# Two-layer trunk with differential, gated-linear and memory attention plus convolutional FFN

A Trainium2 kernel in Tile, and a series of changes to it. Each change is traced through the code, then its result is given.

The kernel runs a differential-attention layer and a gated-linear-attention layer over 512 tokens, each with memory attention and a convolutional gated FFN. The large weights arrive by DMA in the order of `plan`, and each of these matrices is split into high and low parts so that three PE products stand for one. PE instructions keep program order; projection units wait in the `Filler` queue and are popped between attention steps by `fill`, `need` and `flush`. Most work tiles share the tag `xs` with 40 slots, while `mm`, `lg`, `tp` and `sm` have two PSUM banks each. The framework places the waits between engines and frees a tile's slot after its last accessor.

## The inputs

The reference program's inputs, by name, type and shape:

~~~text
x: float32 [1, 512, 1024]
mem: float32 [1, 256, 1024]
rel_bias: float32 [32, 6]
attn_norm: float32 [2, 1024]
ffn_norm: float32 [2, 1024]
mem_norm: float32 [2, 1024]
w_in_diff: float32 [1, 1024, 2560]
diff_qk_norm: float32 [1, 2, 64]
diff_lambda: float32 [1, 4, 64]
diff_out_norm: float32 [1, 128]
w_in_gla: float32 [1, 1024, 2576]
gla_gate_w: float32 [1, 16, 384]
gla_gate_b: float32 [1, 384]
gla_out_norm: float32 [1, 192]
w_mem_kv: float32 [2, 1024, 512]
mem_qk_norm: float32 [2, 2, 64]
w_out: float32 [2, 1024, 1024]
w_up: float32 [2, 1024, 5632]
conv_w: float32 [2, 3, 5632]
conv_b: float32 [2, 5632]
w_down: float32 [2, 2816, 1024]
~~~

## The kernel

This version passes the check below.

~~~python
import math
from collections import deque
from contextlib import ExitStack
import concourse.bass as bass
import concourse.tile as tile
from concourse import mybir
from concourse._compat import with_exitstack
F32 = mybir.dt.float32
F32R = mybir.dt.float32r
I32 = mybir.dt.int32
AF = mybir.ActivationFunctionType
ALU = mybir.AluOpType
AX = mybir.AxisListType
PSUM = bass.MemoryType.PSUM
DRAM = bass.MemoryType.DRAM
D = 1024
S = 512
KT = D // 128
NB = S // 128
MEM = 256
DFF = 2816
NJ = 2 * DFF // 128
EPS = 1e-6
LAM_INIT = 0.8 - 0.6 * math.exp(-0.3 * 0)
WTILE = 1024
HALVES = (6, 5)
XS = 40
WB = 5
class Filler:
    def __init__(self):
        self.q = deque()
        self.credit = 0.0
    def add(self, cost, fn):
        self.q.append((cost, fn))
    def mark(self, name):
        self.q.append((0.0, name))
    def _pop(self):
        cost, fn = self.q.popleft()
        if isinstance(fn, str):
            return fn
        fn()
        self.credit -= cost
        return None
    def fill(self, us):
        self.credit = min(self.credit, 0.0) + us
        while self.q and (self.credit > 0 or isinstance(self.q[0][1], str)):
            self._pop()
    def need(self, name):
        if any(fn == name for _, fn in self.q):
            while self._pop() != name:
                pass
    def flush(self):
        while self.q:
            self._pop()
        self.credit = 0.0
@with_exitstack
def trunk(ctx, tc, x, mem, rel_bias, attn_norm, ffn_norm, mem_norm, w_in_diff, diff_qk_norm,
          diff_lambda, diff_out_norm, w_in_gla, gla_gate_w, gla_gate_b, gla_out_norm, w_mem_kv,
          mem_qk_norm, w_out, w_up, conv_w, conv_b, w_down, consts, onehot, out):
    nc = tc.nc
    mm = nc.tensor.matmul
    V, A, G = nc.vector, nc.scalar, nc.gpsimd
    perm = ctx.enter_context(tc.tile_pool(name="perm", bufs=1))
    xs = ctx.enter_context(tc.tile_pool(name="xs", bufs=1))
    wp = ctx.enter_context(tc.tile_pool(name="wp", bufs=2))
    cp = ctx.enter_context(tc.tile_pool(name="cp", bufs=4))
    ps = ctx.enter_context(tc.tile_pool(name="ps", bufs=2, space=PSUM))
    dr = ctx.enter_context(tc.tile_pool(name="dr", bufs=1, space=DRAM))
    ctx.enter_context(tc.manual_schedule(engines={mybir.EngineType.PE}))
    def bank(tag):
        return ps.tile([128, 512], F32, name=f"ps_{tag}", tag=tag)
    def xtile():
        return xs.tile([128, S], F32, name="xt", tag="xs", bufs=XS)
    def split_tiles(pool=None, tag="xs", bufs=XS):
        pool = pool or xs
        return (pool.tile([128, S], F32R, name=tag + "h", tag=tag, bufs=bufs),
                pool.tile([128, S], F32R, name=tag + "l", tag=tag, bufs=bufs))
    def small(name, bufs=None):
        return cp.tile([128, 16], F32, name=name, tag=name, bufs=bufs)
    def blk(b, w=128):
        return slice(w * b, w * b + w)
    C = perm.tile([128, 768], F32, name="C")
    ident, U, BEU = C[:, 0:128], C[:, 128:256], C[:, 256:384]
    MP, MF = C[:, 384:512].bitcast(I32), C[:, 512:640].bitcast(I32)
    ones = C[:, 640:768]
    A.dma_start(C, consts)
    eps = perm.tile([128, 1], F32, name="eps")
    V.memset(eps, EPS)
    def transpose(dst, src):
        n = src.shape[0]
        nc.tensor.transpose(dst, src, ident[:n, :n])
    def tables(name):
        tc.keep_in_program_order(A.preload_act_table_set(name))
    def newton(v, y, t):
        V.tensor_mul(t, y, y)
        V.scalar_tensor_tensor(t, t, -0.5, v, op0=ALU.mult, op1=ALU.mult)
        V.scalar_tensor_tensor(y, t, 1.5, y, op0=ALU.add, op1=ALU.mult)
    def rsqrt(src, n, inv, on_dve=False, y=None):
        v, t = small("rs_v")[:, :n], small("rs_t")[:, :n]
        y = small("rs_y")[:, :n] if y is None else y
        V.tensor_scalar(v, src, inv, EPS, op0=ALU.mult, op1=ALU.add)
        if on_dve:
            V.tensor_scalar(t.bitcast(I32), v.bitcast(I32), 1, None, op0=ALU.logical_shift_right)
            V.tensor_scalar(y.bitcast(I32), t.bitcast(I32), -1.0, 1597463007.0, op0=ALU.mult, op1=ALU.add)
            newton(v, y, t)
            newton(v, y, t)
        else:
            A.activation(y, src, AF.Ln, scale=inv, bias=eps)
            A.activation(y, y, AF.Exp, scale=-0.5)
        newton(v, y, t)
        return y
    plan, made = [], []
    K8 = tuple(range(KT))
    PASS = ((0, 1, 2, 6, 7), (3, 4, 5))
    def piece(key, src, ks, *ranges):
        plan.append((key, src, ks, ranges))
    for l in range(2):
        piece(("kv", l), w_mem_kv[l], K8, (0, 512))
    for l in range(2):
        if l == 0:
            w = w_in_diff[0]
            piece(("qk", 0), w, K8, (0, 256), (768, 1024))
            piece(("vm", 0), w, K8, (1536, 1792), (2304, 2560))
            piece(("qk", 1), w, K8, (256, 512), (1024, 1280))
            piece(("v", 1), w, K8, (1792, 2304))
            piece(("qk", 2), w, K8, (512, 768), (1280, 1536))
        else:
            w = w_in_gla[0]
            piece(("gm", 1), w, K8, (2304, 2576))
            for c in range(5):
                piece(("g", c), w, K8, (512 * c, min(512 * c + 512, 2304)))
        for i, ks in enumerate(PASS):
            for c in range(4):
                piece(("o", l, i, c), w_out[l], ks, (256 * c, 256 * c + 256))
        base = 0
        for nq in HALVES:
            for q in range(base, base + nq):
                piece(("ua", l, q), w_up[l], K8, (256 * q, 256 * q + 256))
                piece(("ug", l, q), w_up[l], K8, (DFF + 256 * q, DFF + 256 * q + 256))
            for c in range(4):
                piece(("dn", l, base, c), w_down[l], tuple(range(2 * base, 2 * base + 2 * nq)),
                      (256 * c, 256 * c + 256))
            base += nq
    def make_piece():
        key, src, ks, ranges = plan[len(made)]
        src = src.rearrange("(k p) n -> p k n", p=128)
        w = sum(b - a for a, b in ranges)
        step = WTILE // w
        parts = []
        for i in range(0, len(ks), step):
            kk = ks[i:i + step]
            n = len(kk)
            raw, = (wp.tile([128, WTILE], F32, name="raw", tag="raw", bufs=3)[:, :n * w].rearrange(
                "p (k n) -> p k n", k=n),)
            hi, lo = (wp.tile([128, WTILE], F32R, name=t, tag=t, bufs=WB)[:, :n * w].rearrange(
                "p (k n) -> p k n", k=n) for t in ("whi", "wlo"))
            at = 0
            for c0, c1 in ranges:
                j = 0
                while j < n:
                    e = j + 1
                    while e < n and kk[e] == kk[e - 1] + 1:
                        e += 1
                    nc.sync.dma_start(raw[:, j:e, at:at + c1 - c0], src[:, kk[j]:kk[j] + e - j, c0:c1])
                    j = e
                at += c1 - c0
            A.copy(hi, raw)
            V.tensor_sub(lo, raw, hi.bitcast(F32))
            parts += [(hi[:, j], lo[:, j]) for j in range(n)]
        made.append(parts)
    used = [0]
    def weights(key):
        i = used[0]
        assert plan[i][0] == key, (plan[i][0], key)
        while len(made) < min(i + 2, len(plan)):
            make_piece()
        used[0] += 1
        parts, made[i] = made[i], None
        return parts
    def split(hi, lo, src, gain):
        A.activation(hi, src, AF.Copy, scale=gain)
        V.scalar_tensor_tensor(lo, src, gain, hi.bitcast(F32), op0=ALU.mult, op1=ALU.subtract)
    F = Filler()
    def gemm(sh, sl, nb, key, w, evac, hook=None):
        got, open_ = [], {}
        def unit(b, k0, k1):
            if not got:
                got.extend(weights(key))
            if k0 == 0:
                open_[b] = bank("mm")[:, :w]
            p = open_[b]
            for k in range(k0, k1):
                hi, lo = got[k]
                mm(p, sh[k][:, blk(b)], hi, start=k == 0, stop=False)
                mm(p, sh[k][:, blk(b)], lo, start=False, stop=False)
                mm(p, sl[k][:, blk(b)], hi, start=False, stop=k == KT - 1)
            if k1 == KT:
                if hook is not None and b == 0:
                    hook()
                evac(b, open_.pop(b))
        for b in range(nb):
            for k in range(0, KT, 2):
                F.add(6 * w / 2370.0, lambda b=b, k=k: unit(b, k, k + 2))
    def product(p, parts, n, pairs, ids=None):
        for i in range(len(parts)) if ids is None else ids:
            (hi, lo), (bh, bl) = parts[i], pairs[i]
            mm(p, hi[:, blk(n)], bh, start=i == 0, stop=False)
            mm(p, hi[:, blk(n)], bl, start=False, stop=False)
            mm(p, lo[:, blk(n)], bh, start=False, stop=i == len(parts) - 1)
    xT = [None] * KT
    xh, xl = [None] * KT, [None] * KT
    xres = dr.tile([KT, 128, S], F32, name="xres")
    bias_d = dr.tile([6, 128, 640], F32, name="bias_d")
    cols_a = perm.tile([128, 32], F32, name="cols_a")
    cols = perm.tile([128, 32], F32, name="cols")
    cv = [perm.tile([128, 4, NJ], F32, name=f"cv{l}") for l in range(2)]
    gw = perm.tile([17, 384], F32, name="gw")
    nlam = perm.tile([128, 1], F32, name="nlam")
    kmT = [perm.tile([128, 2, MEM], F32, name=f"kmT{l}") for l in range(2)]
    vm = [perm.tile([128, 2, MEM], F32, name=f"vm{l}") for l in range(2)]
    r_x = perm.tile([128, 3, 4], F32, name="r_x")
    r_mem = perm.tile([128, 2], F32, name="r_mem")
    def col(i, t=cols):
        return t[:, i:i + 1]
    c_attn = lambda l, k: col(8 * l + k, cols_a)
    c_mem = lambda l, k: col(16 + 8 * l + k, cols_a)
    c_ffn = lambda l, k: col(8 * l + k)
    c_dq, c_dk = col(16), col(17)
    c_mq = lambda l: col(18 + 2 * l)
    c_mk = lambda l: col(19 + 2 * l)
    c_do = col(22)
    c_go = lambda t: col(23 + t)
    def group_norm(pool, y, nb, ng, d, on_dve=False):
        ss = small("ss")
        for b in range(0, nb, 2):
            sq = xtile()[:, :2 * ng * d]
            A.activation(sq, y[:, b:b + 2].rearrange("p b n -> p (b n)"), AF.Square)
            V.reduce_sum(ss[:, b * ng:(b + 2) * ng], sq.rearrange("p (g d) -> p g d", d=d), axis=AX.X)
        r = rsqrt(ss[:, :nb * ng], nb * ng, 1.0 / d, on_dve)
        yv = y.rearrange("p b (g d) -> p (b g) d", d=d)
        V.tensor_mul(yv, yv, r.unsqueeze(2).to_broadcast([128, nb * ng, d]))
    tables("natural_log_exp_and_others")
    with tc.tile_pool(name="ini", bufs=1) as ip:
        rows_a = ip.tile([32, 128], F32, name="rows_a")
        rows = ip.tile([26, 128], F32, name="rows")
        mt = ip.tile([128, 2, D], F32, name="mt")
        xt = ip.tile([128, NB, D], F32, name="xt_in")
        for b in range(2):
            nc.sync.dma_start(mt[:, b], mem[0, blk(b)])
        A.dma_start(rows_a[16:32], mem_norm.rearrange("l (k p) -> (l k) p", p=128))
        A.dma_start(rows_a[0:16], attn_norm.rearrange("l (k p) -> (l k) p", p=128))
        make_piece()
        for b in range(NB):
            nc.sync.dma_start(xt[:, b], x[0, blk(b)])
        make_piece()
        G.dma_start(rows[0:16], ffn_norm.rearrange("l (k p) -> (l k) p", p=128))
        for c in range(2):
            G.dma_start(rows[16:18, blk(c, 64)], diff_qk_norm[0])
            G.dma_start(rows[18:22, blk(c, 64)], mem_qk_norm.rearrange("l j d -> (l j) d"))
        G.dma_start(rows[22:23], diff_out_norm)
        G.dma_start(rows[23:24], gla_out_norm[:, 0:128])
        G.dma_start(rows[24:25, 0:64], gla_out_norm[:, 128:192])
        G.dma_start(rows[24:25, 64:128], gla_out_norm[:, 0:64])
        G.dma_start(rows[25:26], gla_out_norm[:, 64:192])
        G.dma_start(gw[0:16], gla_gate_w[0])
        G.dma_start(gw[16:17], gla_gate_b)
        memT = ip.tile([128, KT, MEM], F32, name="memT")
        junk = ip.tile([128, D], F32, name="junk")
        p = bank("lg")
        transpose(p[:, :32], rows_a)
        V.tensor_copy(cols_a, p[:, :32])
        def mem_operands(l, src):
            hs, ls = [], []
            for k in range(KT):
                if k % 2 == 0:
                    mh, ml = split_tiles()
                c = blk(k % 2, 256)
                hs.append(mh[:, c])
                ls.append(ml[:, c])
                split(hs[k], ls[k], src(k), c_mem(l, k))
            return hs, ls
        pm = []
        def mem_features(k):
            if k % 2 == 0:
                p = bank(("tp", "lg", "sm")[k // 2 % 3])
                for j in range(2):
                    for b in range(2):
                        transpose(p[:, 256 * j + 128 * b:256 * j + 128 * b + 128], mt[:, b, blk(k + j)])
                pm.append(p)
            return pm[k // 2][:, blk(k % 2, 256)]
        m0 = mem_operands(0, mem_features)
        for i in range(4):
            A.copy(memT[:, 2 * i:2 * i + 2].rearrange("p a b -> p (a b)"), pm[i])
        ssm = small("ss")
        for b in range(2):
            A.activation(junk, mt[:, b], AF.Square, accum_out=ssm[:, b:b + 1])
        rsqrt(ssm[:, :2], 2, 1.0 / D, y=r_mem)
        def mem_kv(l, ops):
            km = xtile().rearrange("p (b n) -> p b n", b=2)
            def ev(b, p):
                A.activation(km[:, b], p[:, :256], AF.Copy, scale=r_mem[:, b:b + 1])
                A.activation(vm[l][:, b], p[:, 256:], AF.Copy, scale=r_mem[:, b:b + 1])
            def keys():
                p = bank("lg")
                for hp in range(2):
                    for b in range(2):
                        transpose(p[:, 256 * hp + 128 * b:256 * hp + 128 * b + 128], km[:, b, blk(hp)])
                A.activation(kmT[l].rearrange("p a b -> p (a b)"), p, AF.Copy, scale=c_mk(l))
            gemm(*ops, 2, ("kv", l), 512, ev)
            F.add(0.0, lambda: group_norm(None, km, 2, 4, 64))
            return keys
        keys = [mem_kv(0, m0)]
        F.fill(5.0)
        ssx = small("ss")
        for k in range(KT):
            p = bank("tp")
            for b in range(NB):
                transpose(p[:, blk(b)], xt[:, b, blk(k)])
            xh[k], xl[k] = split_tiles()
            split(xh[k], xl[k], p, c_attn(0, k))
            xT[k] = xtile()
            A.copy(xT[k], p)
            G.dma_start(xres[k], xT[k])
            if k == 1:
                keys.append(mem_kv(1, mem_operands(1, lambda k: memT[:, k])))
            F.fill(1.9)
        for b in range(NB):
            A.activation(junk, xt[:, b], AF.Square, accum_out=ssx[:, b:b + 1])
        rsqrt(ssx[:, :NB], NB, 1.0 / D, y=r_x[:, 0])
        p = bank("lg")
        transpose(p[:, :26], rows)
        V.tensor_copy(cols[:, :26], p[:, :26])
        for c in (c_dq, c_mq(0), c_mq(1)):
            V.tensor_scalar_mul(c, c, 0.125)
        V.tensor_scalar_mul(c_do, c_do, 1.0 - LAM_INIT)
        for t in range(3):
            V.tensor_scalar_mul(c_go(t), c_go(t), 0.5)
        F.flush()
    def bias_and_lambda(pool):
        rb = xtile()[:32, :6]
        lv, lp = xtile()[:, :256], xtile()[:, :128].rearrange("p (a b) -> p a b", a=2)
        l2 = small("l2")[:, :2]
        nc.sync.dma_start(rb, rel_bias)
        parts = []
        for c in (slice(0, 512), slice(512, 640)):
            n = c.stop - c.start
            oh = xtile()[:32, :n]
            nc.sync.dma_start(oh, onehot[:, c])
            parts.append((c, n, oh))
        nc.sync.dma_start(lv, diff_lambda[0].rearrange("a b -> (a b)").partition_broadcast(128))
        def run():
            for c, n, oh in parts:
                p = bank("lg")
                mm(p[:6, :n], rb, oh, start=True, stop=True)
                bs = xtile()[:6, :n]
                V.tensor_copy(bs, p[:6, :n])
                nc.sync.dma_start(bias_d[:, :, c], bs.unsqueeze(1).to_broadcast([6, 128, n]))
            lv4 = lv.rearrange("p (a c b) -> p a c b", a=2, c=2)
            V.tensor_mul(lp, lv4[:, :, 0], lv4[:, :, 1])
            V.reduce_sum(l2, lp, axis=AX.X)
            A.activation(l2, l2, AF.Exp)
            V.scalar_tensor_tensor(nlam, l2[:, 1:2], -LAM_INIT, l2[:, 0:1], op0=ALU.add, op1=ALU.subtract)
        return run
    def conv_rows(pool, l):
        cw = conv_w[l].rearrange("t (j p) -> (t j) p", p=128)
        cr = [pool.tile([88, 128], F32, name="cr", bufs=4) for _ in range(2)]
        nc.sync.dma_start(cr[0], cw[0:88])
        nc.sync.dma_start(cr[1][0:44], cw[88:132])
        nc.sync.dma_start(cr[1][44:88], conv_b[l].rearrange("(j p) -> j p", p=128))
        return cr
    def conv_columns(cr, l):
        p = bank("tp")
        for q in range(2):
            transpose(p[:, blk(q, 88)], cr[q])
        V.tensor_copy(cv[l].rearrange("p a b -> p (a b)"), p[:, :176])
    class MemAttn:
        def __init__(self, pool, l, qm, mix, on_dve):
            self.pool, self.l, self.qm, self.mix, self.on_dve = pool, l, qm, mix, on_dve
            self.live = {}
        def norm(self):
            group_norm(self.pool, self.qm, NB, 4, 64, self.on_dve)
        def queries(self):
            self.qT = [xtile() for _ in range(2)]
            for hp in range(2):
                p = bank("tp")
                for b in range(NB):
                    transpose(p[:, blk(b)], self.qm[:, b, blk(hp)])
                A.activation(self.qT[hp], p, AF.Copy, scale=c_mq(self.l))
        def logits(self, u):
            b, j = divmod(u, 2)
            if j == 0:
                self.sm = small("smm")
            pl = bank("lg")
            hh = blk(j, 64)
            for hp in range(2):
                mm(pl[:, blk(hp, 256)], self.qT[hp][hh, blk(b)], kmT[self.l][hh, hp], start=True, stop=True)
            nm = small("nmm")
            V.tensor_reduce(nm[:, :2], pl.rearrange("p (a b) -> p a b", a=2), axis=AX.X, op=ALU.max, negate=True)
            pe = xtile()
            for hp in range(2):
                A.activation(pe[:, blk(hp, 256)], pl[:, blk(hp, 256)], AF.Exp, bias=nm[:, hp:hp + 1],
                             accum_out=self.sm[:, 2 * hp + j:2 * hp + j + 1])
            self.live[u] = pe, self.sm
        def turn(self, u):
            pe, sm = self.live[u]
            pt = bank("tp")
            for t in range(4):
                transpose(pt[:, blk(t)], pe[:, blk(t)])
            pT = xtile()
            V.tensor_copy(pT, pt)
            self.live[u] = pT, sm
        def values(self, u):
            b, j = divmod(u, 2)
            pT, sm = self.live.pop(u)
            if j == 0:
                self.po = bank("sm")
            po = self.po
            for hp in range(2):
                h = 2 * hp + j
                for kb in range(2):
                    mm(po[:, blk(h, 64)], pT[:, blk(2 * hp + kb)], vm[self.l][:, kb, blk(h, 64)],
                       start=kb == 0, stop=kb == 1)
            if j:
                rc = small("rcm")
                V.reciprocal(rc[:, :4], sm[:, :4])
                V.tensor_mul(self.qm[:, b].rearrange("p (h d) -> p h d", d=64),
                             po[:, :256].rearrange("p (h d) -> p h d", d=64),
                             rc[:, :4].unsqueeze(2).to_broadcast([128, 4, 64]))
        def finish(self):
            for hp in range(2):
                p = bank("tp")
                for b in range(NB):
                    transpose(p[:, blk(b)], self.qm[:, b, blk(hp)])
                mh, ml = split_tiles()
                split(mh, ml, p, 1.0)
                self.mix[6 + hp] = (mh, ml)
        def slot(self, t):
            if 0 <= t - 2 < 8:
                self.values(t - 2)
            if 0 <= t < 8:
                self.logits(t)
            if 0 <= t - 1 < 8:
                self.turn(t - 1)
            if t == 11:
                self.finish()
    def diff_layer(pool, mix):
        r = r_x[:, 0]
        qm = pool.tile([128, NB, MEM], F32, name="qm", bufs=1)
        v0 = pool.tile([128, NB, 256], F32, name="v0", bufs=1)
        v12 = pool.tile([128, NB, 512], F32, name="v12", bufs=1)
        vs = [v0, v12[:, :, 0:256], v12[:, :, 256:512]]
        qk = {}
        def halves(d0, d1):
            def ev(b, p):
                A.activation(d0[:, b], p[:, :256], AF.Copy, scale=r[:, b:b + 1])
                A.activation(d1[:, b], p[:, 256:], AF.Copy, scale=r[:, b:b + 1])
            return ev
        def project_qk(pr):
            qk[pr] = (pool.tile([128, NB, 256], F32, name="qs", bufs=1),
                      pool.tile([128, NB, 256], F32, name="ks", bufs=1))
            gemm(xh, xl, NB, ("qk", pr), 512, halves(*qk[pr]))
            F.mark(f"qk{pr}")
        heads = {}
        def norms(pr):
            F.need(f"qk{pr}")
            for t in qk[pr]:
                group_norm(pool, t, NB, 4, 64)
        def prepare(h):
            pr, j = divmod(h, 2)
            t2 = []
            for src, g, nm in zip(qk[pr], (c_dq, c_dk), ("qT", "kT")):
                dst = pool.tile([128, S], F32, name=nm, bufs=3)
                p = bank("tp")
                for b in range(NB):
                    transpose(p[:, blk(b)], src[:, b, blk(j)])
                A.activation(dst, p, AF.Copy, scale=g)
                t2.append(dst)
            sm = cp.tile([128, 16], F32, name="smd", tag="smd")
            heads[h] = dict(q=t2[0], k=t2[1], s2=sm.rearrange("p (m b) -> p m b", b=8),
                            nm=small("nmd"), rc=small("rcd"), v=vs[pr], j=j)
        live = {}
        def logits(u):
            h, i = divmod(u, 4)
            H = heads[h]
            nk = 128 * (i + 1)
            s2, nm, rc = H["s2"], H["nm"], H["rc"]
            if i == 0:
                bt = H["bt"] = pool.tile([128, S], F32, name="bt", bufs=2)
                src = bass.AP(tensor=bias_d.tensor, offset=bias_d[h].offset + 127, ap=[[639, 128], [1, 512]])
                nc.sync.dma_start(bt, src)
                G.memset(bt[0:64, 448:512], -1e30)
            e = []
            for m in range(2):
                hh = blk(m, 64)
                pl = bank("lg")
                mm(pl[:, :nk], H["q"][hh, blk(i)], H["k"][hh, :nk], start=True, stop=True)
                em = xtile()
                n1 = nm[:, 2 * i + m:2 * i + m + 1]
                V.tensor_tensor_reduce(
                    out=em[:, :nk], in0=pl[:, :nk], in1=H["bt"][:, 384 - 128 * i:512], scale=-1.0,
                    scalar=1e38, op0=ALU.add, op1=ALU.min, accum_out=n1)
                A.activation(em[:, :nk], em[:, :nk], AF.Exp, scale=-1.0, bias=n1,
                             accum_out=s2[:, m, i:i + 1])
                e.append(em)
            V.reciprocal(rc[:, 2 * i:2 * i + 1], s2[:, 1, i:i + 1])
            V.tensor_scalar(rc[:, 2 * i + 1:2 * i + 2], rc[:, 2 * i:2 * i + 1],
                            s2[:, 0, i:i + 1], nlam, op0=ALU.mult, op1=ALU.mult)
            V.scalar_tensor_tensor(e[1][:, :nk], e[1][:, :nk], rc[:, 2 * i + 1:2 * i + 2],
                                   e[0][:, :nk], op0=ALU.mult, op1=ALU.add)
            live[u] = e[1]
        def turn(u):
            i = u % 4
            nk = 128 * (i + 1)
            pt = bank("tp")
            for kb in range(i + 1):
                transpose(pt[:, blk(kb)], live[u][:, blk(kb)])
            wT = xtile()
            A.copy(wT[:, :nk], pt[:, :nk])
            live[u] = wT
        def values(u):
            h, i = divmod(u, 4)
            H = heads[h]
            if i == 0:
                F.need(f"v{h // 2}")
                H["po"] = bank("sm")
            po, wT = H["po"], live.pop(u)
            for kb in range(i + 1):
                mm(po[:, blk(i)], wT[:, blk(kb)], H["v"][:, kb, blk(H["j"])], start=kb == 0, stop=kb == i)
            if i == 3:
                rs = small("rs0")
                V.reciprocal(rs[:, :NB], H["s2"][:, 0, :NB])
                o = H["o"] = pool.tile([128, NB, 128], F32, name="o", bufs=2)
                V.tensor_mul(o, po.rearrange("p (b d) -> p b d", d=128),
                             rs[:, :NB].unsqueeze(2).to_broadcast([128, NB, 128]))
                group_norm(pool, o, NB, 1, 128)
        def finish(h):
            p = bank("tp")
            for b in range(NB):
                transpose(p[:, blk(b)], heads[h]["o"][:, b])
            mh, ml = split_tiles()
            split(mh, ml, p, c_do)
            mix[h] = (mh, ml)
        run = bias_and_lambda(pool)
        project_qk(0)
        gemm(xh, xl, NB, ("vm", 0), 512, halves(v0, qm))
        F.fill(4.0)
        for f in keys:
            f()
            F.fill(2.0)
        norms(0)
        run()
        F.flush()
        ma = MemAttn(pool, 0, qm, mix, False)
        ma.norm()
        prepare(0)
        prepare(1)
        M0 = 6
        for t in range(28):
            if t == 0:
                project_qk(1)
                gemm(xh, xl, NB, ("v", 1), 512, lambda b, p: A.activation(
                    v12[:, b], p, AF.Copy, scale=r[:, b:b + 1]))
                F.mark("v1")
            if t == 8:
                project_qk(2)
            if t in (6, 14):
                norms(t // 8 + 1)
            if t == 8:
                crs = [conv_rows(pool, l) for l in range(2)]
            if t in (15, 16):
                conv_columns(crs[t - 15], t - 15)
            if t == 18:
                load_x()
                out_proj(0, mix, 0, None)
            f = 2.1 if t < 16 else 1.3
            if t in (7, 15):
                prepare(t // 4 + 1)
                prepare(t // 4 + 2)
            if t == 2:
                ma.queries()
            if t < 24:
                logits(t)
            if 0 <= t - 2 < 24:
                values(t - 2)
            F.fill(f)
            if 0 <= t - 1 < 24:
                turn(t - 1)
            ma.slot(t - M0)
            F.fill(f)
            if t % 4 == 3 and t >= 7:
                finish(t // 4 - 1)
        F.flush()
    def gla_layer(pool, mix, acc):
        r = r_x[:, 2]
        qm = pool.tile([128, NB, MEM], F32, name="qm", bufs=1)
        q = pool.tile([128, NB, 384], F32, name="q", bufs=1)
        k = pool.tile([128, NB, 384], F32, name="k", bufs=1)
        v = pool.tile([128, NB, 768], F32, name="gv", bufs=1)
        rr = pool.tile([128, NB, 768], F32, name="rr", bufs=1)
        la = pool.tile([128, NB, 384], F32, name="la", bufs=1)
        gl = pool.tile([128, NB, 16], F32, name="gl", bufs=1)
        glT = xtile()[:17]
        rq, rh = small("rq"), small("rh")
        def scales():
            token_rsqrt(acc, 2, True)
            V.tensor_scalar_mul(rq[:, :NB], r, 96.0 ** -0.5)
            V.tensor_scalar_mul(rh[:, :NB], r, 0.5)
        def copy(dst, src, b, sc=r):
            A.activation(dst, src, AF.Copy, scale=sc[:, b:b + 1])
        def ev_gl(b, p):
            copy(gl[:, b], p[:, :16], b)
            copy(qm[:, b], p[:, 16:], b)
        def ev_r(b, p, off, w):
            th = xtile()[:, :w]
            d = rr[:, b, off:off + w]
            A.activation(th, p, AF.Tanh, scale=rh[:, b:b + 1])
            copy(d, p, b)
            V.scalar_tensor_tensor(d, th, 1.0, d, op0=ALU.add, op1=ALU.mult)
        def ev0(b, p):
            copy(q[:, b], p[:, :384], b, rq)
            copy(k[:, b, :128], p[:, 384:], b)
        def ev1(b, p):
            copy(k[:, b, 128:], p[:, :256], b)
            copy(v[:, b, :256], p[:, 256:], b)
        gemm(xh, xl, NB, ("gm", 1), 272, ev_gl, scales)
        F.flush()
        gemm(xh, xl, NB, ("g", 0), 512, ev0)
        gemm(xh, xl, NB, ("g", 1), 512, ev1)
        F.mark("qk")
        gemm(xh, xl, NB, ("g", 2), 512, lambda b, p: copy(v[:, b, 256:], p, b))
        F.mark("v")
        gemm(xh, xl, NB, ("g", 3), 512, lambda b, p: ev_r(b, p, 0, 512))
        F.mark("r0")
        gemm(xh, xl, NB, ("g", 4), 256, lambda b, p: ev_r(b, p, 512, 256))
        F.mark("r1")
        ma = MemAttn(pool, 1, qm, mix, True)
        G.memset(glT, 1.0)
        F.fill(1.0)
        p = bank("tp")
        for b in range(NB):
            transpose(p[:16, blk(b)], gl[:, b])
        V.tensor_copy(glT[:16], p[:16])
        ma.norm()
        F.fill(2.0)
        for b in range(NB):
            pz = bank("lg")
            mm(pz[:, :384], glT[:, blk(b)], gw, start=True, stop=True)
            t = xtile()[:, :384]
            A.activation(t, pz[:, :384], AF.Abs)
            A.activation(t, t, AF.Exp, scale=-1.0)
            A.activation(t, t, AF.Ln, bias=1.0)
            V.scalar_tensor_tensor(la[:, b], pz[:, :384], 0.0, t, op0=ALU.min, op1=ALU.subtract)
            F.fill(1.5)
        tables("exp_and_others")
        ma.queries()
        F.fill(2.0)
        for t in range(12):
            ma.slot(t)
            F.fill(2.0)
        two = [[xtile()[:96] for _ in range(2)] for _ in range(2)]
        ie, ed, qi, ke, ki = (xtile()[:96] for _ in range(5))
        s = xtile()
        kd, o_ = {}, {}
        def decays(h):
            eg = two[0][h % 2]
            hs = blk(h, 96)
            pg, pd = bank("lg"), bank("lg")
            for b in range(NB):
                mm(pg[:96, blk(b)], la[:, b, hs], U, start=True, stop=True)
                mm(pd[:96, blk(b)], la[:, b, hs], BEU, start=True, stop=True)
            A.activation(eg, pg[:96], AF.Exp, scale=1.0 / 16)
            A.activation(ie, pg[:96], AF.Exp, scale=-1.0 / 16)
            A.activation(ed, pd[:96], AF.Exp, scale=1.0 / 16)
        def products(h):
            eg, qe = two[0][h % 2], two[1][h % 2]
            hs = blk(h, 96)
            pq, pk = bank("tp"), bank("tp")
            for b in range(NB):
                transpose(pq[:96, blk(b)], q[:, b, hs])
            for b in range(NB):
                transpose(pk[:96, blk(b)], k[:, b, hs])
            V.tensor_mul(qe, pq[:96], eg)
            V.tensor_mul(ki, pk[:96], ie)
            V.tensor_mul(qi, pq[:96], ie)
            V.tensor_mul(ke, pk[:96], eg)
            V.tensor_mul(ed, pk[:96], ed)
        def scores(h):
            qe = two[1][h % 2]
            G.memset(s, 0.0)
            sv = s.rearrange("p (b n) -> p b n", b=NB)
            for a_, b_, M in ((ki, qe, MP), (ke, qi, MF)):
                pp = bank("lg")
                for b in range(NB):
                    mm(pp[:, blk(b)], a_[:, blk(b)], b_[:, blk(b)], start=True, stop=True)
                V.copy_predicated(sv, M.unsqueeze(1).to_broadcast([128, NB, 128]),
                                  pp.rearrange("p (b n) -> p b n", b=NB))
        def turn_keys(h):
            pt = bank("tp")
            for b in range(NB):
                transpose(pt[:, blk(b, 96)], ed[:, blk(b)])
            kd[h] = pool.tile([128, NB, 96], F32, name="kd", bufs=1)
            A.copy(kd[h].rearrange("p b d -> p (b d)"), pt[:, :384])
        state = {}
        def states(h, b2):
            eg = two[0][h % 2]
            if h:
                F.need("v")
            pkv = bank("lg"), bank("lg")
            for c in range(2):
                for b in (2 * b2, 2 * b2 + 1):
                    if 2 * b + c < 7:
                        mm(pkv[c][:96, blk(b % 2, 192)], kd[h][blk(c, 64), b], v[blk(c, 64), b, blk(h, 192)],
                           start=True, stop=True)
            for n in range(4 * b2, min(4 * b2 + 4, 7)):
                b, c = divmod(n, 2)
                sl = pkv[c][:96, blk(b % 2, 192)]
                sn = pool.tile([96, 192], F32, name="st", bufs=4)
                if n == 0:
                    V.tensor_copy(sn, sl)
                else:
                    V.scalar_tensor_tensor(sn, state[n - 1], eg[:, 64 * n + 63:64 * n + 64], sl,
                                           op0=ALU.mult, op1=ALU.add)
                state[n] = sn
        def outputs(h, b2):
            qe = two[1][h % 2]
            hv = blk(h, 192)
            if b2 == 0:
                o_[h] = pool.tile([128, NB, 192], F32, name="go", bufs=1)
            po = bank("sm")
            for b in (2 * b2, 2 * b2 + 1):
                oc = blk(b % 2, 192)
                if b:
                    mm(po[:, oc], s[:, blk(b)], v[:, b, hv], start=True, stop=False)
                else:
                    for c in range(2):
                        mm(po[blk(c, 64), oc], s[:, blk(c, 64)], v[:, b, hv], start=True, stop=c == 0)
                for c in range(2):
                    n = 2 * b + c
                    if n:
                        mm(po[blk(c, 64), oc], qe[:, blk(n, 64)], state[n - 1], start=False, stop=True)
            A.copy(o_[h][:, 2 * b2:2 * b2 + 2].rearrange("p b d -> p (b d)"), po[:, :384])
        def gate(h):
            F.need(f"r{h // 2}")
            group_norm(pool, o_[h], NB, 1, 192, True)
            V.tensor_mul(rr[:, :, blk(h, 192)], rr[:, :, blk(h, 192)], o_[h])
        def finish(pair):
            for t in range(3 * pair, 3 * pair + 3):
                p = bank("tp")
                for b in range(NB):
                    transpose(p[:, blk(b)], rr[:, b, blk(t)])
                mh, ml = split_tiles()
                split(mh, ml, p, c_go(t % 3))
                mix[t] = (mh, ml)
        f = 2.0
        decays(0)
        F.need("qk")
        F.fill(f)
        products(0)
        F.fill(f)
        for h in range(4):
            scores(h)
            F.fill(f)
            turn_keys(h)
            if h < 3:
                decays(h + 1)
            F.fill(f)
            states(h, 0)
            F.fill(f)
            outputs(h, 0)
            states(h, 1)
            if h < 3:
                products(h + 1)
            F.fill(f)
            outputs(h, 1)
            gate(h)
            F.fill(f)
            if h == 2:
                finish(0)
                F.need("r1")
                load_x()
                out_proj(1, mix, 0, None)
        F.fill(22.0)
        finish(1)
        F.flush()
    def load_x():
        for k in range(KT):
            xT[k] = xtile()
            nc.sync.dma_start(xT[k], xres[k])
    def update(n, p, gain, acc):
        V.tensor_add(xT[n], xT[n], p)
        if gain is None:
            return
        xh[n], xl[n] = split_tiles()
        split(xh[n], xl[n], xT[n], gain(n))
        sq = xtile()
        A.activation(sq, xT[n], AF.Square)
        if acc[0] is not None:
            (V if n == KT - 1 else G).tensor_add(sq, sq, acc[0])
        acc[0] = sq
    def token_rsqrt(acc, i, on_dve):
        p = bank("sm")
        for b in range(NB):
            mm(p[:, b:b + 1], acc[0][:, blk(b)], ones[:, 0:1], start=True, stop=True)
        return rsqrt(p[:, :NB], NB, 1.0 / D, on_dve, y=r_x[:, i])
    def out_proj(l, mix, part, acc):
        ks = PASS[part]
        got = {}
        def unit(c, n, i):
            if i == 0:
                if n == 0:
                    got[c] = weights(("o", l, part, c))
                got["p"] = bank("mm")
            p = got["p"]
            product(p, got[c], n, [mix[k] for k in ks], (i,))
            if i == len(ks) - 1:
                update(2 * c + n, p, None if acc is None else (lambda k: c_ffn(l, k)), acc)
        for c in range(4):
            for n in range(2):
                for i in range(len(ks)):
                    F.add(0.65, lambda c=c, n=n, i=i: unit(c, n, i))
    def ffn(pool, l, acc):
        rB = pool.tile([128, S], F32, name="rB", bufs=1)
        us = [pool.tile([128, S + 2], F32, name=f"u{i}", bufs=1) for i in range(4)]
        for u in us:
            G.memset(u[:, 0:2], 0.0)
        nu = [0]
        def up(parts, n):
            i = nu[0]
            nu[0] += 1
            p = bank("mm" if i % 4 < 2 else "sm")
            product(p, parts, n, list(zip(xh, xl)))
            return p, us[i % 4]
        def conv(p, u, j):
            V.tensor_mul(u[:, 2:], p, rB)
            c = pool.tile([128, S], F32, name="cvo", bufs=6)
            A.activation(c, u[:, 2:], AF.Identity, scale=cv[l][:, 2, j:j + 1], bias=cv[l][:, 3, j:j + 1])
            V.scalar_tensor_tensor(c, u[:, 1:S + 1], cv[l][:, 1, j:j + 1], c, op0=ALU.mult, op1=ALU.add)
            V.scalar_tensor_tensor(c, u[:, 0:S], cv[l][:, 0, j:j + 1], c, op0=ALU.mult, op1=ALU.add)
            return c
        def row_scales(r):
            p = bank("sm")
            for b in range(NB):
                dg = pool.tile([128, 128], F32, name="dg", bufs=2)
                V.tensor_scalar_mul(dg, ident, r[:, b:b + 1])
                mm(p[:, blk(b)], ones, dg, start=True, stop=True)
            A.copy(rB, p)
        base = 0
        for half, nq in enumerate(HALVES):
            mids = []
            for q in range(base, base + nq):
                wa = weights(("ua", l, q))
                wg = None
                for n in range(2):
                    ua = up(wa, n)
                    wg = wg or weights(("ug", l, q))
                    if q == 0 and n == 0:
                        r = token_rsqrt(acc, 1, False)
                    ug = up(wg, n)
                    if q == 0 and n == 0:
                        row_scales(r)
                    ca = conv(*ua, 2 * q + n)
                    cg = conv(*ug, 22 + 2 * q + n)
                    A.activation(cg, cg, AF.Silu)
                    V.tensor_mul(ca, ca, cg)
                    mh, ml = split_tiles() if len(mids) < 7 else split_tiles(pool, "mid", 14)
                    A.copy(mh, ca)
                    V.tensor_sub(ml, ca, mh.bitcast(F32))
                    mids.append((mh, ml))
            last = half == 1
            if last and l == 0:
                tables("natural_log_exp_and_others")
            acc2 = [None]
            todo = []
            def to_out(c):
                for n in range(2):
                    ot = xtile()
                    p = bank("mm" if n == 0 else "sm")
                    for b in range(NB):
                        transpose(p[:, blk(b)], xT[2 * c + n][:, blk(b)])
                    if n:
                        A.copy(ot, p)
                    else:
                        V.tensor_copy(ot, p)
                    nc.sync.dma_start(out[0, :, blk(2 * c + n)].rearrange("(b p) n -> p b n", p=128),
                                      ot.rearrange("p (b n) -> p b n", b=NB))
            for c in range(4):
                pn = bank("lg"), bank("tp")
                parts = weights(("dn", l, base, c))
                for n in range(2):
                    product(pn[n], parts, n, mids)
                    if n == 0 and todo:
                        to_out(todo.pop())
                for n in range(2):
                    update(2 * c + n, pn[n], (lambda k: c_attn(1, k)) if last and l == 0 else None, acc2)
                    if last and l == 0:
                        nc.sync.dma_start(xres[2 * c + n], xT[2 * c + n])
                if last and l == 1:
                    todo.append(c)
            if todo:
                to_out(todo.pop())
            base += nq
        return acc2
    acc = None
    for l in range(2):
        with tc.tile_pool(name=f"at{l}", bufs=2) as pool:
            mix = [None] * 8
            if l == 0:
                diff_layer(pool, mix)
            else:
                gla_layer(pool, mix, acc)
            acc = [None]
            out_proj(l, mix, 1, acc)
            F.flush()
        with tc.tile_pool(name=f"ff{l}", bufs=2) as pool:
            acc = ffn(pool, l, acc)
_INS = ["x", "mem", "rel_bias", "attn_norm", "ffn_norm", "mem_norm", "w_in_diff", "diff_qk_norm",
        "diff_lambda", "diff_out_norm", "w_in_gla", "gla_gate_w", "gla_gate_b", "gla_out_norm",
        "w_mem_kv", "mem_qk_norm", "w_out", "w_up", "conv_w", "conv_b", "w_down"]
def _constants():
    import numpy as np
    i = np.arange(128)
    same = (i[:, None] // 64) == (i[None, :] // 64)
    le = i[:, None] <= i[None, :]
    c = np.zeros((128, 768), np.float32)
    c[:, 0:128] = np.eye(128)
    c[:, 128:256] = same & le
    c[:, 256:384] = same & ~le
    c[:, 384:512] = same & le
    c[:, 512:640] = same & ~le
    c[:, 640:768] = 1.0
    rel = np.arange(640) - 511
    n = np.abs(rel)
    large = 8 + sum((n >= t).astype(np.int64) for t in (12, 16, 23, 32, 46, 64, 91))
    bucket = np.where(n < 8, n, large) + np.where(rel > 0, 16, 0)
    onehot = (np.arange(32)[:, None] == bucket[None, :]).astype(np.float32)
    return c, onehot
def kernel(**inputs):
    import numpy as np
    import concourse.bacc as _bacc
    import concourse.tile as _tile
    from concourse.bass_utils import run_bass_kernel_spmd as _run
    nc = _bacc.Bacc("TRN2", target_bir_lowering=False, num_devices=1)
    arrays, args = {}, []
    c, onehot = _constants()
    named = [(n, inputs[n]) for n in _INS] + [("consts", c), ("onehot", onehot)]
    for name, a in named:
        a = np.ascontiguousarray(a)
        arrays[f"in_{name}_dram"] = a
        args.append(nc.dram_tensor(f"in_{name}_dram", a.shape, mybir.dt.from_np(a.dtype),
                                   kind="ExternalInput").ap())
    args.append(nc.dram_tensor("out_0_dram", (1, S, D), F32, kind="ExternalOutput").ap())
    with _tile.TileContext(nc) as tc:
        trunk(tc, *args)
    r = _run(nc, [arrays], core_ids=[0])
    return r.results[0]["out_0_dram"]
~~~

## The check

Each version is built for the chip and then run in the instruction-level simulator with its race detector on. The run must end, and the outputs must be finite and agree with the reference within bounds. A version can fail by a data race (a PSUM bank conflict among them), a semaphore race, a deadlock, NaN or inf, wrong values, a read of memory that it has not written, or a refusal by the build. The simulator fills memory that was never written with NaN and refuses most reads of bytes that still belong to an earlier tile. Tile gives a tile its slot at its first write; tiles of one tag take their slots in the order in which the code first writes them, while other ready work may be reordered; a deadlock over slots is found when the kernel is built.

## Change 1, to the kernel above

This one passes the check and is taken as given; a later change starts from it.

~~~diff
--- before.py
+++ after.py
@@ -50,6 +50,7 @@
             while self._pop() != name:
                 pass
     def flush(self):
+        print("FLUSH",round(sum(c for c,_ in self.q),1))
         while self.q:
             self._pop()
         self.credit = 0.0
@@ -111,7 +112,7 @@
         return y
     plan, made = [], []
     K8 = tuple(range(KT))
-    PASS = ((0, 1, 2, 6, 7), (3, 4, 5))
+    PASS = ((0, 1), (2, 3, 6, 7), (4, 5)), ((0, 1, 2, 6, 7), (3, 4, 5))
     def piece(key, src, ks, *ranges):
         plan.append((key, src, ks, ranges))
     for l in range(2):
@@ -129,7 +130,7 @@
             piece(("gm", 1), w, K8, (2304, 2576))
             for c in range(5):
                 piece(("g", c), w, K8, (512 * c, min(512 * c + 512, 2304)))
-        for i, ks in enumerate(PASS):
+        for i, ks in enumerate(PASS[l]):
             for c in range(4):
                 piece(("o", l, i, c), w_out[l], ks, (256 * c, 256 * c + 256))
         base = 0
@@ -245,10 +246,10 @@
         rows = ip.tile([26, 128], F32, name="rows")
         mt = ip.tile([128, 2, D], F32, name="mt")
         xt = ip.tile([128, NB, D], F32, name="xt_in")
+        nc.sync.dma_start(rows_a[16:32], mem_norm.rearrange("l (k p) -> (l k) p", p=128))
+        nc.sync.dma_start(rows_a[0:16], attn_norm.rearrange("l (k p) -> (l k) p", p=128))
         for b in range(2):
             nc.sync.dma_start(mt[:, b], mem[0, blk(b)])
-        A.dma_start(rows_a[16:32], mem_norm.rearrange("l (k p) -> (l k) p", p=128))
-        A.dma_start(rows_a[0:16], attn_norm.rearrange("l (k p) -> (l k) p", p=128))
         make_piece()
         for b in range(NB):
             nc.sync.dma_start(xt[:, b], x[0, blk(b)])
@@ -569,9 +570,11 @@
                 crs = [conv_rows(pool, l) for l in range(2)]
             if t in (15, 16):
                 conv_columns(crs[t - 15], t - 15)
-            if t == 18:
+            if t == 14:
                 load_x()
                 out_proj(0, mix, 0, None)
+            if t == 20:
+                out_proj(0, mix, 1, None)
             f = 2.1 if t < 16 else 1.3
             if t in (7, 15):
                 prepare(t // 4 + 1)
@@ -656,7 +659,7 @@
         F.fill(2.0)
         for t in range(12):
             ma.slot(t)
-            F.fill(2.0)
+            F.fill(2.4)
         two = [[xtile()[:96] for _ in range(2)] for _ in range(2)]
         ie, ed, qi, ke, ki = (xtile()[:96] for _ in range(5))
         s = xtile()
@@ -725,7 +728,7 @@
             qe = two[1][h % 2]
             hv = blk(h, 192)
             if b2 == 0:
-                o_[h] = pool.tile([128, NB, 192], F32, name="go", bufs=1)
+                o_[h] = pool.tile([128, NB, 192], F32, name="go", bufs=2)
             po = bank("sm")
             for b in (2 * b2, 2 * b2 + 1):
                 oc = blk(b % 2, 192)
@@ -739,10 +742,10 @@
                     if n:
                         mm(po[blk(c, 64), oc], qe[:, blk(n, 64)], state[n - 1], start=False, stop=True)
             A.copy(o_[h][:, 2 * b2:2 * b2 + 2].rearrange("p b d -> p (b d)"), po[:, :384])
-        def gate(h):
-            F.need(f"r{h // 2}")
-            group_norm(pool, o_[h], NB, 1, 192, True)
-            V.tensor_mul(rr[:, :, blk(h, 192)], rr[:, :, blk(h, 192)], o_[h])
+        def gate(pair):
+            F.need(f"r{pair}")
+            for h in (2 * pair, 2 * pair + 1):
+                V.tensor_mul(rr[:, :, blk(h, 192)], rr[:, :, blk(h, 192)], o_[h])
         def finish(pair):
             for t in range(3 * pair, 3 * pair + 3):
                 p = bank("tp")
@@ -751,7 +754,7 @@
                 mh, ml = split_tiles()
                 split(mh, ml, p, c_go(t % 3))
                 mix[t] = (mh, ml)
-        f = 2.0
+        f = 2.5
         decays(0)
         F.need("qk")
         F.fill(f)
@@ -766,19 +769,21 @@
             F.fill(f)
             states(h, 0)
             F.fill(f)
+            if h == 2:
+                gate(0)
             outputs(h, 0)
             states(h, 1)
             if h < 3:
                 products(h + 1)
             F.fill(f)
             outputs(h, 1)
-            gate(h)
+            group_norm(pool, o_[h], NB, 1, 192, True)
             F.fill(f)
             if h == 2:
                 finish(0)
-                F.need("r1")
                 load_x()
                 out_proj(1, mix, 0, None)
+        gate(1)
         F.fill(22.0)
         finish(1)
         F.flush()
@@ -803,7 +808,7 @@
             mm(p[:, b:b + 1], acc[0][:, blk(b)], ones[:, 0:1], start=True, stop=True)
         return rsqrt(p[:, :NB], NB, 1.0 / D, on_dve, y=r_x[:, i])
     def out_proj(l, mix, part, acc):
-        ks = PASS[part]
+        ks = PASS[l][part]
         got = {}
         def unit(c, n, i):
             if i == 0:
@@ -909,7 +914,7 @@
             else:
                 gla_layer(pool, mix, acc)
             acc = [None]
-            out_proj(l, mix, 1, acc)
+            out_proj(l, mix, len(PASS[l]) - 1, acc)
             F.flush()
         with tc.tile_pool(name=f"ff{l}", bufs=2) as pool:
             acc = ffn(pool, l, acc)
~~~

## Change 2, on top of change 1

This one passes the check and is taken as given; some later changes start from it.

~~~diff
--- before.py
+++ after.py
@@ -50,7 +50,6 @@
             while self._pop() != name:
                 pass
     def flush(self):
-        print("FLUSH",round(sum(c for c,_ in self.q),1))
         while self.q:
             self._pop()
         self.credit = 0.0
~~~

## Change 3, to the kernel above

~~~diff
--- before.py
+++ after.py
@@ -587,6 +587,8 @@
                 turn(t - 1)
             ma.slot(t - M0)
             F.fill(f)
+            if t in (7, 8, 15, 16):
+                prepare(2 * (t // 7) + (t + 1) % 8)
             if t % 4 == 3 and t >= 7:
                 finish(t // 4 - 1)
         F.flush()
@@ -656,7 +658,7 @@
         F.fill(2.0)
         for t in range(12):
             ma.slot(t)
-            F.fill(2.0)
+            F.fill(2.4)
         two = [[xtile()[:96] for _ in range(2)] for _ in range(2)]
         ie, ed, qi, ke, ki = (xtile()[:96] for _ in range(5))
         s = xtile()
@@ -725,7 +727,7 @@
             qe = two[1][h % 2]
             hv = blk(h, 192)
             if b2 == 0:
-                o_[h] = pool.tile([128, NB, 192], F32, name="go", bufs=1)
+                o_[h] = pool.tile([128, NB, 192], F32, name="go", bufs=2)
             po = bank("sm")
             for b in (2 * b2, 2 * b2 + 1):
                 oc = blk(b % 2, 192)
~~~

The change adds `prepare` calls at steps 7, 8, 15 and 16 beside the existing ones, raises the GLA memory-attention fill to 2.4, and gives `go` two buffers. Two things are to be checked: whether pair 1's `qs` and `ks` still hold their slots when `prepare(3)` reads them after `project_qk(2)`, and whether three `qT` and `kT` buffers serve the added calls without a slot deadlock.

The added line evaluates to `prepare(2)` at step 7, `prepare(3)` at 8, `prepare(4)` at 15 and `prepare(5)` at 16, each repeating a head already prepared. `qs` and `ks` have one buffer, and pair 2's tiles take the slots at their first write, in the evacuation of `("qk", 2)`. The filler starts step 0 empty, then holds 32 units of 1.296 for `("qk", 1)` and `("v", 1)`. Steps 0 to 8 grant 9 × 4.2 = 37.8, which pops 30 units. Two `("v", 1)` units still stand ahead of `("qk", 2)` when the added `prepare(3)` reads pair 1, so those slots are still pair 1's.

The first `qT` and `kT` of heads 2 to 5 lose their place in `heads` before any `logits` reads them, so each is free after its own write. Around step 8 the readable ones are heads 1, 2 and 3; around 16 they are 3, 4 and 5: three buffers. Heads 2 and 4 are replaced before `logits(8)` and `logits(16)`, heads 3 and 5 before 12 and 20. In `gla_layer`, `gate(h)` still reads `o_[h]` in its own step, and `F.need("r1")` precedes `load_x`.

Verdict: it passes the check.

Result: the version passed the check.

## Change 4, on top of change 2

~~~diff
--- before.py
+++ after.py
@@ -779,6 +779,8 @@
             group_norm(pool, o_[h], NB, 1, 192, True)
             F.fill(f)
             if h == 2:
+                gate(0)
+                F.fill(2.6)
                 finish(0)
                 load_x()
                 out_proj(1, mix, 0, None)
~~~

The change inserts `gate(0)` and `F.fill(2.6)` before `finish(0)` at `h == 2`, keeping the `gate(0)` that precedes `outputs(2, 0)`. Two things are to be checked: whether the `rr` columns of heads 0 and 1 are multiplied by their `o_` tiles exactly once before `finish(0)`, and whether `o_[0]` still owns its `go` slot at every read after `o_[2]` is first written.

`gate(0)` carries no guard: for heads 0 and 1 it runs `V.tensor_mul(rr[:, :, blk(h, 192)], rr[:, :, blk(h, 192)], o_[h])` in place. At `h == 2` it is called before `outputs(2, 0)` and, with the added lines, again after `group_norm` of `o_[2]`. The columns 0:384 of `rr` then hold the gate times `o_` squared. `finish(0)` transposes exactly those columns, `blk(t)` for `t` 0 to 2, into `mix[0]` to `mix[2]`, and `out_proj(1, mix, 0, None)` adds their product to the residual.

The `go` tag has two slots, held by `o_[0]` and `o_[1]` until their last reader, now the second `gate(0)`. The `A.copy` in `outputs(2, 0)` waits for that release. The second call's `F.need("r0")` finds its mark already popped and queues no matmul, and its multiplies read only `rr`, `o_[0]` and `o_[1]`, none of which depends on `o_[2]`. They are ready, go ahead of the waiting norm, and free the slots.

The tiles are intact and the build has no circle; the double multiplication alone decides, and the layer's output is wrong.

Verdict: it gives wrong values.

Result: the version gave wrong values.

~~~text
output 0 (1, 512, 1024): relative error 1.049e+00 (under 2e-2 is asked for); farthest at (0, 160, 738): -51.65058898925781 for 14.800887107849121
~~~

## Change 5, on top of change 2

~~~diff
--- before.py
+++ after.py
@@ -658,7 +658,7 @@
         F.fill(2.0)
         for t in range(12):
             ma.slot(t)
-            F.fill(2.4)
+            F.fill(2.0)
         two = [[xtile()[:96] for _ in range(2)] for _ in range(2)]
         ie, ed, qi, ke, ki = (xtile()[:96] for _ in range(5))
         s = xtile()
@@ -727,7 +727,7 @@
             qe = two[1][h % 2]
             hv = blk(h, 192)
             if b2 == 0:
-                o_[h] = pool.tile([128, NB, 192], F32, name="go", bufs=2)
+                o_[h] = pool.tile([128, NB, 192], F32, name="go", bufs=1)
             po = bank("sm")
             for b in (2 * b2, 2 * b2 + 1):
                 oc = blk(b % 2, 192)
~~~

The change lowers the fill after each memory-attention slot in `gla_layer` from 2.4 to 2.0 and cuts the `go` tag from two buffers to one. Two things are to be checked: whether `load_x` can still get its `xs` slots with the GLA projection units left in the filler, and whether every read of `o_[h]`, including `gate`, precedes the first write of `o_[h + 1]`.

At `load_x` the filler has been popped to `r0`, so `("g", 4)` is still queued: 16 slots for `xh` and `xl`, 10 for `mix`, 7 for head 3's tiles and 8 for `xT` make 41 of 40. `scores(3)` follows with no `xs` request and releases `qi`, `ke` and `ki`. That place closes by itself, but the code stops earlier.

With `bufs=1`, `o_[0]` owns the only `go` slot until `gate(0)` reads it at `h == 2`, while the `A.copy` in `outputs(1, 0)` first writes `o_[1]` at `h == 1`. That copy waits for `gate(0)`. `gate(0)` needs `rr` from all four `ev_r` calls of `("g", 3)`. The first of them is queued behind `group_norm` of `o_[1]`, and its `th` shares tag `xs` with that norm's `sq`, so `sq` must be written first. `sq` is the square of `o_[1]`, which the waiting copy has not written.

So blocks 0 and 1 of `("g", 3)` keep both `mm` banks and block 2 gets none. Four `whi` slots stay with `("g", 3)` and one with `("g", 4)`, whose second part waits, and `raw` backs up behind it. The circle is closed.

Verdict: it deadlocks.

Result: the version deadlocked.

~~~text
DeadlockException: Deadlock detected!
Tile go_6334 (needed by I-6342, InstTensorCopy from kernel.py::743) is waiting for a slot of tag 'go' (without tag= or offset=, a tile's tag is its name) of pool 'at1' (bufs=1); all of that tag's slots are held by go_6150.
Tile whi_6376 (needed by I-6379, InstTensorCopy from kernel.py::167) is waiting for a slot of tag 'whi' (without tag= or offset=, a tile's tag is its name) of pool 'wp' (bufs=5); all of that tag's slots are held by whi_6060, whi_6066, whi_6072, whi_6078, whi_6370.
Tile raw_6902 (needed by I-6905, InstDMACopy from kernel.py::164) is waiting for a slot of tag 'raw' (without tag= or offset=, a tile's tag is its name) of pool 'wp' (bufs=3); all of that tag's slots are held by raw_6375, raw_6720, raw_6727.
[cut]
~~~
